# A change to a kernel

A Trainium2 kernel in Tile. Each change is traced through the code before it is run; then its result is given, and at the end why.

## The inputs

From the reference program:

~~~python
D_MODEL = 2048
BATCH = 1
SEQ = 256
DEPTH = 2
DIFF_HEADS = 8
DIFF_HEAD_DIM = 64
DIFF_WIDTH = DIFF_HEADS * 2 * DIFF_HEAD_DIM
PARTIAL_ROPE_DIM = DIFF_HEAD_DIM // 4
MLA_HEADS = 8
MLA_Q_RANK = 512
MLA_KV_RANK = 256
MLA_NOPE_DIM = 128
MLA_ROPE_DIM = 64
MLA_V_DIM = 128
MLA_WIDTH = MLA_HEADS * MLA_V_DIM
IN_SIZES = (DIFF_WIDTH, DIFF_WIDTH, DIFF_WIDTH, MLA_Q_RANK, MLA_KV_RANK, MLA_ROPE_DIM, D_MODEL, D_MODEL)
IN_COLS = 3 * DIFF_WIDTH + MLA_Q_RANK + MLA_KV_RANK + MLA_ROPE_DIM + 2 * D_MODEL
D_FF = -((-8 * D_MODEL) // (3 * 256)) * 256
PLE_DIM = 256
ROPE_THETA = 500000.0
Q_BLOCK = 128
NORM_EPS = 1e-6
SUBLN_EPS = 1e-5
kernel_name = 'hybrid_diffattn_mla_gated_encoder'
_drawn_inputs = setup_inputs
def setup_inputs(seed: int = 0) -> dict:
    key = jax.random.key(seed)
    ks = iter(jax.random.split(key, 32))
    f32 = jnp.float32
    def w(shape, fan_in):
        return jax.random.normal(next(ks), shape, f32) * (fan_in ** -0.5)
    def gain(shape):
        return 1.0 + 0.02 * jax.random.normal(next(ks), shape, f32)
    x = jax.random.normal(next(ks), (BATCH, SEQ, D_MODEL), f32)
    p = jax.random.normal(next(ks), (DEPTH, BATCH, SEQ, PLE_DIM), f32)
    offsets = jax.random.randint(next(ks), (BATCH, 1), 0, SEQ, dtype=jnp.int32)
    positions = jnp.arange(SEQ, dtype=jnp.int32)[None, :] + offsets
    return {
        'x': x,
        'p': p,
        'positions': positions,
        'g_mix': gain((DEPTH, D_MODEL)),
        'w_in': w((DEPTH, D_MODEL, IN_COLS), D_MODEL),
        'lambda_q1': 0.1 * jax.random.normal(next(ks), (DEPTH, DIFF_HEAD_DIM), f32),
        'lambda_k1': 0.1 * jax.random.normal(next(ks), (DEPTH, DIFF_HEAD_DIM), f32),
        'lambda_q2': 0.1 * jax.random.normal(next(ks), (DEPTH, DIFF_HEAD_DIM), f32),
        'lambda_k2': 0.1 * jax.random.normal(next(ks), (DEPTH, DIFF_HEAD_DIM), f32),
        'g_subln': gain((DEPTH, 2 * DIFF_HEAD_DIM)),
        'g_q_latent': gain((DEPTH, MLA_Q_RANK)),
        'w_q_up': w((DEPTH, MLA_Q_RANK, MLA_HEADS * (MLA_NOPE_DIM + MLA_ROPE_DIM)), MLA_Q_RANK),
        'g_kv_latent': gain((DEPTH, MLA_KV_RANK)),
        'w_kv_up': w((DEPTH, MLA_KV_RANK, MLA_HEADS * (MLA_NOPE_DIM + MLA_V_DIM)), MLA_KV_RANK),
        'w_branch_diff': w((DEPTH, DIFF_WIDTH, D_MODEL), DIFF_WIDTH),
        'w_branch_mla': w((DEPTH, MLA_WIDTH, D_MODEL), MLA_WIDTH),
        'w_out': w((DEPTH, D_MODEL, D_MODEL), D_MODEL),
        'g_ffn': gain((DEPTH, D_MODEL)),
        'w_gate_up': w((DEPTH, D_MODEL, 2 * D_FF), D_MODEL),
        'w_down': w((DEPTH, D_FF, D_MODEL), D_FF),
        'w_ple_in': w((DEPTH, PLE_DIM, D_MODEL), PLE_DIM),
        'g_ple': gain((DEPTH, D_MODEL)),
        'w_ple_gate': w((DEPTH, D_MODEL, D_MODEL), D_MODEL),
        'g_final': gain((D_MODEL,)),
    }
def setup_inputs(seed=0):
    import zlib
    import numpy as np
    out = dict(_drawn_inputs(seed))
    spreads = {}
    factors = {'g_mix': 3.196,
     'g_subln': 5.048,
     'g_q_latent': 8.0,
     'g_kv_latent': 8.0,
     'g_ffn': 3.364,
     'g_ple': 153.422,
     'g_final': 23.891}
    for name, (base, spread) in spreads.items():
        noise = np.random.default_rng([zlib.crc32(name.encode()), seed]).standard_normal(out[name].shape)
        drawn = base * np.exp(spread * noise) if base else spread * noise
        out[name] = jnp.asarray(drawn.astype(out[name].dtype))
    for name, factor in factors.items():
        out[name] = (out[name] * factor).astype(out[name].dtype)
    return out
~~~

## The kernel

This version passes the check below. Parts that the changes do not touch are left out, as marked.

~~~python
import itertools
import math
from contextlib import ExitStack
import numpy as np
import concourse.bass as bass
import concourse.tile as tile
from concourse import mybir
from concourse._compat import with_exitstack
from concourse.masks import make_identity
F32 = mybir.dt.float32
F32R = mybir.dt.float32r
I32 = mybir.dt.int32
AF = mybir.ActivationFunctionType
ALU = mybir.AluOpType
AX = mybir.AxisListType
P = 128
T = 256
DM = 2048
NC = DM // P
DEPTH = 2
DH = 8
MH = 8
QR = 512
KVR = 256
DFF = 5632
NF = DFF // P
PLE = 256
THETA = 500000.0
EPS = 1e-6
SUB_EPS = 1e-5
MLA_SCALE = (128 + 64) ** -0.5
FF_PARTS = ((0, 14), (14, 28), (28, 44))
PT = 8
W_BUFS = 4
WARM = 8
BOTH = 14
PAD = 96 - 64 - 8
STEP = 48
GAPS = {("fa", 0): (8, 0), ("fc", 0): (48, 0), ("fa", 7): (0, 16)}
KR_GAP = 56
DIFF_SCALE = 0.125
NARROW_AT = 4
FIRST = 7
LATE = 3
PLACES = {24: ["N0"], 59: ["S0", "N1"], 112: ["S1", "T0"], 124: ["O0"], 148: ["S2", "T1"], 160: ["O1"], 176: ["S3", "T2"], 188: ["O2"], 210: ["S4", "T3"], 222: ["O3"], 234: ["S5", "T4"],
          240: ["O4"], 256: ["R0", "T5"], 268: ["S6", "O5"], 297: ["S7", "T6", "F0"], 337: ["O6", "T7"], 361: ["O7"], 416: ["S8"], 424: ["F4"], 428: ["F5"],
          432: ["F6", "S9"], 438: ["F7", "T8"], 480: ["S10", "T9"], 495: ["O9"]}
NO_SYNC = mybir.DependencyInfo(mybir.DependencyClass.NoSync, mybir.DependencyReason.DATA)
TWO_PI = 2.0 * math.pi
C1 = 6.28125
C2 = float(np.float32(math.floor((TWO_PI - C1) * 2.0**20) / 2.0**20))
C3 = float(np.float32(TWO_PI - C1 - C2))
ROUND = 12582912.0
PI_IN = float(np.nextafter(np.float32(math.pi), np.float32(0)))
@with_exitstack
def encoder(ctx, tc, x, p, positions, cols, lams, wq, wk, wv, wcq, wckv, wkr, wga, wgb,
            w_q_up, w_kn, w_v, w_bd, w_bm, w_out, w_gate, w_up, w_down, w_pin, w_pg, rope_c, out):
    nc = tc.nc
    V, A, PE = nc.vector, nc.scalar, nc.tensor
    PSUM = bass.MemoryType.PSUM
    pool = lambda name, bufs=1, **k: ctx.enter_context(tc.tile_pool(name=name, bufs=bufs, **k))
    const = pool("const")
    wts = pool("wts")
    tmp = pool("tmp")
    stat = pool("stat")
    ps_mm = pool("ps_mm", 4, space=PSUM)
    ps_s = pool("ps_s", 2, space=PSUM)
    ps_at = pool("ps_at", 2, space=PSUM)
    def scratch(tag, bufs, n=T):
        return tmp.tile([P, n], F32, tag=tag, name=tag, bufs=bufs)
    def bank(ps=ps_at, tag="at", name="at", shape=(P, 2 * T)):
        return ps.tile(list(shape), F32, tag=tag, name=name)
    def tt(o, a, b, op):
        return V.tensor_tensor(out=o, in0=a, in1=b, op=op)
    def stt(o, a, s, b, op0, op1):
        return V.scalar_tensor_tensor(out=o, in0=a, scalar=s, in1=b, op0=op0, op1=op1)
    def ts(o, a, s1, s2, op0, op1=ALU.bypass):
        return V.tensor_scalar(out=o, in0=a, scalar1=s1, scalar2=s2, op0=op0, op1=op1)
    ua = [const.tile([P, 2 * T], F32R, name=f"ua{j}") for j in range(NC)]
    ub = [const.tile([P, 2 * T], F32R, name=f"ub{j}") for j in range(NC)]
    def slot(name):
        def at(j, dt=F32):
            before, behind = GAPS.get((name, j), (0, 0))
            t = const.tile([P, before + 2 * T + behind], dt, tag=f"{name}{j}", name=f"{name}{j}")
            return t[:, before : before + 2 * T].rearrange("p (c t) -> p c t", c=2)
        return at
    fa, fb, fc = slot("fa"), slot("fb"), slot("fc")
    def operand(t):
        return t.rearrange("p c t -> p (c t)")
    xT = const.tile([P, NC, T], F32, name="xT")
    gcol = const.tile([P, cols.shape[1] + PAD], F32, name="gcol")[:, : cols.shape[1]]
    rc = const.tile([P, rope_c.shape[1]], F32, name="rc")
    nc.scalar.dma_start(gcol, cols)
    off = {}
    at = 0
    for name, n in COLS:
        off[name] = at
        at += n
    def g(name, i=0):
        return gcol[:, off[name] + i : off[name] + i + 1]
    ident = const.tile([P, P], F32, name="ident")
    make_identity(nc, ident)
    ones_r = const.tile([P, P], F32R, name="ones")
    ones = ones_r.bitcast(F32)
    V.memset(ones, 1.0)
    times = const.tile([P, 6], F32, name="times")
    for k, value in enumerate((4.0 / DM, -4.0 / DM, 4.0 * EPS, -4.0 * EPS, -0.5)):
        nc.gpsimd.memset(times[:, k : k + 1], value)
    halves = rc[:, 4 : 4 + P]
    aside = [fa(j) for j in range(5)]
    posi = aside[0][:, 0, :].bitcast(I32)
    posf = aside[0][:, 1, :]
    got = []
    def tables():
        V.tensor_copy(posf, posi)
        for i, name in enumerate("pm"):
# ... lines 117 to 127 left out
            cs = const.tile([P, T], F32, name="cos_" + name)
            sn = const.tile([P, T], F32, name="sin_" + name)
# ... lines 130 to 134 left out
    neg_lam = const.tile([P, DEPTH], F32, name="neg_lam")
    gsub = const.tile([P, DEPTH], F32, name="gsub")
    lam_s = const.tile([P, DEPTH, 2], F32, name="lam_s")
    lam_in = tmp.tile([P, 2, T], F32, tag="E", name="lam_in", bufs=2).rearrange("p l (f d) -> p l f d", f=4)
    def small_loads():
        for o, i in (
            (rc, rope_c),
            (posi, positions.to_broadcast([P, T])),
            (lam_in, lams.to_broadcast([P, DEPTH * 256]).rearrange("p (l f d) -> p l f d", l=DEPTH, f=4)),
        ):
            tc.keep_in_program_order(nc.sync.dma_start(o, i))
    def lambdas():
        prs = fb(2)
        for i in range(DEPTH):
            lam_init = 0.8 - 0.6 * math.exp(-0.3 * i)
            pr = prs[:, i, :128].rearrange("p (f d) -> p f d", f=2)
            tt(pr, lam_in[:, i, 0:2, :], lam_in[:, i, 2:4, :], ALU.mult)
            V.tensor_reduce(out=lam_s[:, i, :], in_=pr, axis=AX.X, op=ALU.add)
            A.activation(lam_s[:, i, :], lam_s[:, i, :], AF.Exp)
            tt(neg_lam[:, i : i + 1], lam_s[:, i, 1:2], lam_s[:, i, 0:1], ALU.subtract)
            ts(neg_lam[:, i : i + 1], neg_lam[:, i : i + 1], -lam_init, None, ALU.add)
            ts(gsub[:, i : i + 1], g("g_subln", i), 1.0 - lam_init, None, ALU.mult)
    def piece(src, n, high=0, low=0):
        w = wts.tile([P, PT * P], F32, tag="w32", name="w32", bufs=W_BUFS)
        lo = wts.tile([P, PT * P + 64], F32R, tag="wlo", name="wlo", bufs=3)[:, low : low + PT * P]
        if not step:
            step.append(wts.tile([P, STEP], F32, tag="step", name="step", bufs=1))
            nc.gpsimd.memset(step[0], 0.0)
        hi = wts.tile([P, PT * P + 64], F32R, tag="whi", name="whi", bufs=3)[:, high : high + PT * P]
# ... lines 164 to 170 left out
        for k in range(len(srcs)):
            s = slice(k * m, (k + 1) * m)
            last_split[:] = A.activation(hi[:, s], w[:, s], AF.Copy), tt(lo[:, s], w[:, s], hi[:, s].bitcast(F32), ALU.subtract)
        if chores:
            with after_splits():
                chores.pop(0)()
        return hi, lo
    def squared(c):
        for j in range(c // 2, c // 2 + 2):
            sq0.append(fb(j))
            A.activation(sq0[j], xT[:, 2 * j : 2 * j + 2, :], AF.Square)
            if j:
                tt(sq0[0], sq0[0], sq0[j], ALU.add)
    last_split, last_mm, chores, sq0, step, blocks, ordered, recent, late = [], [], [], [], [], [], [], [], []
    narrow_first = []
    def after_splits():
        stack = ExitStack()
        for i in last_split:
            stack.enter_context(tc.issue_after(i.ins))
        return stack
    def emit(acc, hi, lo, at, us, first, last, inside=None):
        for j, u in enumerate(us):
            s, start, stop = slice((at + j) * P, (at + j + 1) * P), first and j == 0, last and j == len(us) - 1
            lead = PE.matmul(acc, hi[:, s], u, start=start, stop=False)
            if inside and inside[0] == j:
                with tc.issue_after(lead.ins):
                    inside[1]()
            rest = PE.matmul(acc[:, T:], lo[:, s], u[:, :T], start=False, stop=stop)
            if blocks:
                behind(lead.ins, blocks[-1][1])
                behind(rest.ins, lead.ins)
            if ordered:
                blocks.append((lead.ins, rest.ins))
            if late and j == LATE:
                pair_, = late
                behind(pair_[0], recent[0][1])
                behind(pair_[1], pair_[0])
                behind(lead.ins, pair_[1])
                late.clear()
            recent[:] = [(lead.ins, rest.ins)]
            if inside and inside[0] == j:
                tc.keep_in_program_order(rest)
    def product(src, us, inside=None, new=False):
        acc = bank(ps_mm, "mm", "mm")
        n = len(us)
        for a in range(0, n, PT):
            m = min(PT, n - a)
            hi, lo = piece(src[:, a * P : (a + m) * P], m)
            emit(acc, hi, lo, 0, us[a : a + m], a == 0, a + m == n, inside and (inside[0] - a, inside[1]))
        if new:
            late[:] = recent
        return acc
    def pair(src, us):
        n = len(us)
        hi, lo = piece(src.rearrange("n p m -> p n m"), 2 * n)
        for j in range(2):
            acc = bank(ps_mm, "mm", "mm")
            emit(acc, hi, lo, j * n, us, True, True)
            yield acc
    def joined(acc, o=None):
        t = scratch("join", 3)
        A.activation(t, acc[:, T:], AF.Copy)
        o = scratch("a", 4) if o is None else o
        tt(o, acc[:, :T], t, ALU.add)
        return o
    def split(u, src, gain=None):
        hi, lo = u[:, :T], u[:, T:]
        if gain is None:
            return A.activation(hi, src, AF.Copy), tt(lo, src, hi.bitcast(F32), ALU.subtract)
        return A.activation(hi, src, AF.Copy, scale=gain), stt(lo, src, gain, hi.bitcast(F32), ALU.mult, ALU.subtract)
    def rsqrt(src, n, eps, width):
        v, y, a = (stat.tile([P, 2 * DH], F32, tag="r" + s, name="r" + s, bufs=2)[:, :width] for s in "vya")
        ts(v, src, 1.0 / n, eps, ALU.mult, ALU.add)
        ts(y.bitcast(I32), v.bitcast(I32), -0.5, 1597463007.0, ALU.mult, ALU.add)
        for _ in range(3):
            stt(a, y, -0.5, y, ALU.mult, ALU.mult)
            tt(a, a, v, ALU.mult)
            stt(y, a, 1.5, y, ALU.add, ALU.mult)
        return y
    def rsqrt_column(src, y, tag):
        c = stat.tile([P, 2], F32, tag="c" + tag, name="c" + tag, bufs=1)
        z = stat.tile([P, 1], F32, tag="z" + tag, name="z" + tag, bufs=1)
        h = stat.tile([P, 1], F32, tag="h" + tag, name="h" + tag, bufs=1)
        yield stt(c, times[:, :2], src, times[:, 2:4], ALU.mult, ALU.add)
        yield nc.gpsimd.tensor_tensor(out=z, in0=c[:, 0:1], in1=times[:, 4:5], op=ALU.pow)
        yield stt(h, z, c[:, 1:2], z, ALU.mult, ALU.mult)
        yield stt(y, h, 3.0, z, ALU.add, ALU.mult)
    def square_into(acc, src, first):
        if first:
            A.activation(acc, src, AF.Square)
        else:
            sq = scratch("sq", 2)
            A.activation(sq, src, AF.Square)
            tt(acc, acc, sq, ALU.add)
    def in_parts(sums):
        u = stat.tile([P, 2 * T], F32R, tag="sums", name="sums", bufs=1)
        split(u, sums)
        return u
    def row_norm(u, together=False):
        s = bank()
        for j in range(2):
            i = PE.matmul(s[:, :T], ones_r, u[:, j * T : (j + 1) * T], start=j == 0, stop=j == 1)
            if together:
                tc.keep_in_program_order(i)
        v, a = (scratch("sh", 2) for _ in range(2))
        y = stat.tile([P, T], F32, tag="row", name="row", bufs=2)
        ts(v, s[:, :T], 1.0 / DM, EPS, ALU.mult, ALU.add)
# ... lines 278 to 283 left out
    def column(row):
        t = scratch("sh", 2)
        c = stat.tile([P, 2], F32, tag="rcol", name="rcol", bufs=1)
        for b in range(2):
            tt(t[:, b * P : (b + 1) * P], row[:, b * P : (b + 1) * P], ident, ALU.mult)
        V.tensor_reduce(out=c, in_=t.rearrange("p (b t) -> p b t", b=2), axis=AX.X, op=ALU.add)
        return c
    def norm(sums, n):
        s = bank()
        for j, a in enumerate(sums):
            for b in range(2):
                PE.matmul(s[:, b : b + 1], a[:, b * P : (b + 1) * P], ones[:, 0:1], start=j + b == 0, stop=j + b == len(sums))
        return rsqrt(s[:, 0:2], n, EPS, 2)
    def spread(col, behind):
        s, group = bank(), []
        for b in range(2):
            i = PE.matmul(s[:, b * P : (b + 1) * P], col[:, b : b + 1].to_broadcast([P, P]), ident, start=b == 0, stop=b == 1)
            group.append(i.ins)
            if behind:
                tc.keep_in_program_order(i)
        groups["N"].append(group)
        row = stat.tile([P, T], F32, tag="row", name="row", bufs=2)
        i = A.activation(row, s[:, :T], AF.Copy)
        if behind:
            with tc.issue_after(i.ins):
                A.activation(stat.tile([P, 2], F32, tag="table", name="table", bufs=1), ones[:, 0:2], AF.Exp)
        return row
    def normed(sums, *products):
        rows, parts = [], in_parts(sums)
        inside = (), (2, lambda: rows.append(row_norm(parts, True))), None
        got = [joined(product(w, us, i, i is inside[0])) for (w, us), i in zip(products, inside)]
        return rows[0], got
    def squares():
        return stat.tile([P, T], F32, tag="ssq", name="ssq", bufs=2)
    def stream(us, gain):
        acc = squares()
        def add(c):
            split(us[c], xT[:, c, :], g(gain, c))
            square_into(acc, xT[:, c, :], c == 0)
        return acc, add
    def accumulate(n, acc):
        tt(xT[:, n, :], xT[:, n, :], acc[:, :T], ALU.add)
        tt(xT[:, n, :], xT[:, n, :], acc[:, T:], ALU.add)
    krs = [const.tile([P, gap + 2 * T], F32R, name=f"kr{j}")[:, gap:] for j, gap in enumerate((KR_GAP, 0))]
    for t in krs:
        nc.gpsimd.memset(t.bitcast(F32), 0.0)
    def halves_of_pair():
        rows = [slice(64 * j, 64 * j + 64) for j in range(2)]
        return [(rows[j], rows[1 - j], slice(j * T, (j + 1) * T)) for j in range(2)]
    def twice(o, a, scale=1.0):
        A.activation(o.rearrange("p (h t) -> p h t", h=2), a.rearrange("p (h t) -> p h t", h=1).to_broadcast([P, 2, T]), AF.Copy, scale=scale)
        return halves_of_pair()
    def stacked(o, a, scale=None):
        for s, other, t in twice(o, a, scale or 1.0):
            if scale is None:
                tt(o[other, t], a[s], o[s, t].bitcast(F32), ALU.subtract)
            else:
                stt(o[other, t], a[s], scale, o[s, t].bitcast(F32), ALU.mult, ALU.subtract)
    def cleared(rest):
        for _, other, t in halves_of_pair():
            nc.gpsimd.memset(rest[other, t].bitcast(F32), 0.0)
    def mirrored(o, rest, a):
        for s, other, t in twice(o, a):
            tt(rest[s, t], a[s], o[s, t].bitcast(F32), ALU.subtract)
            A.activation(o[other, t], o[s, t].bitcast(F32), AF.Copy)
    def rotated(a, c_, s_, o=None):
        if o is None:
            r = bank()[:, :T]
            groups["R"].append([PE.matmul(r, halves, a, start=True, stop=True).ins])
        else:
            r = a
        t = scratch("sh", 2)
        V.stream_shuffle(t, r, SWAP16)
        tt(t, t, s_, ALU.mult)
        tt(a, r, c_, ALU.mult)
        tt(a, a, t, ALU.add)
        if o is None:
            hi, rest = krs
            A.activation(hi[:, :T], a, AF.Copy)
            for j in range(2):
                s, t = slice(64 * j, 64 * j + 64), slice(j * T, (j + 1) * T)
                tt(rest[s, t], a[s], hi[s, :T].bitcast(F32), ALU.subtract)
        else:
            stacked(o, a)
    def narrow(src, us):
        acc = bank(ps_mm, "mm", "mm")
        w = wts.tile([P, PT * P], F32, tag="w32", name="w32", bufs=W_BUFS)
        nc.sync.dma_start(w, src)
        w = w.rearrange("p (c m) -> p c m", m=64)
        for a in range(0, NC, PT):
            both = wts.tile([P, PT * P + 64], F32R, tag="whi", name="whi", bufs=3)[:, : PT * P]
            hi, lo = (both.rearrange("p (c f m) -> p c f m", f=2, m=64)[:, :, f, :] for f in range(2))
            part = w[:, a : a + PT, :]
            A.activation(hi, part, AF.Copy)
            tt(lo, part, hi.bitcast(F32), ALU.subtract)
            for j in range(PT):
                i = PE.matmul(acc, both[:, j * P : (j + 1) * P], us[a + j], start=a + j == 0, stop=a + j == NC - 1)
                if a + j == 0:
                    narrow_first[:] = [i.ins]
        return acc
    def three(q, k):
        return [(q[:, :T], k[:, T:]), (q[:, T:], k[:, :T]), (q[:, :T], k[:, :T])]
    def scores(*maps):
# ... lines 387 to 390 left out
        for j, b in steps_:
            for S, pairs in reversed(list(zip(Ss, maps))):
                q, k = pairs[j]
                one = len(maps) == 1
                start, stop = j == 0 and (one or b == 0), j == len(pairs) - 1 and (one or b == 1)
                group.append(PE.matmul(S[:, b, :], q[:, b * P : (b + 1) * P], k, start=start, stop=stop).ins)
        groups["S"].append(group)
        return Ss
    def exps(S, E, scale=1.0):
        nm, sm, rs = (stat.tile([P, 2], F32, tag=t, name=t, bufs=4) for t in ("nm", "sm", "rsum"))
        V.tensor_reduce(out=nm, in_=S, axis=AX.X, op=ALU.max, negate=True)
        if scale != 1.0:
            ts(nm, nm, scale, None, ALU.mult)
        for b in range(2):
            last_exp[0] = first = A.activation(E[:, b, :], S[:, b, :], AF.Exp, bias=nm[:, b : b + 1], scale=scale, accum_out=sm[:, b : b + 1])
            if not first_exp:
                first_exp.append(first.ins)
        V.reciprocal(out=rs, in_=sm)
        return rs
    def turned(W, parts=False):
        tp, group = bank(shape=(P, 2, T)), []
        for kb in range(2):
            for b in range(2):
                group.append(PE.transpose(tp[:, kb, b * P : (b + 1) * P], W[:, b, kb * P : (kb + 1) * P], ident).ins)
        groups["T"].append(group)
        if len(step) == 1:
            step.append(tmp.tile([P, 16], F32, tag="gap", name="gap", bufs=1))
            nc.gpsimd.memset(step[1], 0.0)
        wt = [tmp.tile([P, 2, T], F32R if parts else F32, tag="wt", name="wt", bufs=4) for _ in range(1 + parts)]
        A.activation(wt[0], tp, AF.Copy)
        if not parts:
            return wt[0]
        tt(wt[1], tp, wt[0].bitcast(F32), ALU.subtract)
        return wt
    def head(vals, kb, h):
        return vals[:, kb, h // 4, (h % 4) * P : (h % 4 + 1) * P]
    def weights(tag="E", dt=F32):
        return tmp.tile([P, 2, T], dt, tag=tag, name=tag, bufs=2)
    groups = {k: [] for k in "NSTOFR"}
    def behind(late, early):
        tc.add_manual_dep(late, early.name, NO_SYNC, reason="order of matmuls")
    def place(block, names):
        lead, rest = blocks[block]
        parts = [lead, *(i for name in names for i in groups[name[0]][int(name[1:])])]
        for early, late in zip(parts, parts[1:]):
            behind(late, early)
        behind(rest, parts[-1])
        behind(blocks[block + 1][0], parts[-1])
    last_exp = [None]
    first_exp = []
    SWAP16 = [(j + 16) % 32 for j in range(32)]
    ROPE16 = [(j + 8) if j < 8 else (j - 8) if j < 16 else j for j in range(32)]
    def first_chunk(into, u, hi, lo):
        for parts in (((hi, 0), (hi, T)), ((lo, 0),)):
            for b in range(2):
                for w, t in parts:
                    tc.keep_in_program_order(PE.matmul(into[b], u[:, t + b * P : t + (b + 1) * P], w, start=w is hi and t == 0, stop=False))
    def values(src, us, load=None):
        vals = stat.tile([P, 2, 2, 512], F32, tag="vals", name="vals", bufs=1)
        n = len(us)
        order = [(half, a, 2) for half in range(2) for a in range(0, n, 2)]
        if load:
            order = [(None, a, 1) for a in range(BOTH)] + [(half, BOTH, n - BOTH) for half in range(2)]
        banks = {}
        for half, a, m in order:
            if a == 0:
                for k in (0, 1) if half is None else (half,):
                    banks[k] = [bank(ps_mm, "mm", "mmv") for _ in range(2)]
            if load and not half:
                load(a, m)
            if half is None:
                hi, lo = piece([src[k][:, a * 512 : (a + 1) * 512] for k in range(2)], 8, 32, 16)
            else:
                hi, lo = piece(src[half][:, a * 512 : (a + m) * 512], 4 * m, 32, 16)
            for j in range(2 if half is None else m):
                k, c = (j, a) if half is None else (half, a + j)
                s = slice(j * 512, (j + 1) * 512)
                if load and c == 0:
                    first_chunk(banks[k], us[0], hi[:, s], lo[:, s])
                    continue
                for b in range(2):
                    xh = us[c][:, b * P : (b + 1) * P]
                    xl = us[c][:, T + b * P : T + (b + 1) * P]
                    PE.matmul(banks[k][b], xh, hi[:, s], start=c == 0, stop=False)
                    PE.matmul(banks[k][b], xl, hi[:, s], start=False, stop=False)
                    last_mm[:] = [PE.matmul(banks[k][b], xh, lo[:, s], start=False, stop=c == n - 1)]
            if half or a + m < n:
                yield
            if a + m == n:
                for b in range(2):
                    A.activation(vals[:, b, half, :], banks[half][b], AF.Copy)
                if not half:
                    yield vals
    A.activation(lam_s[:, 0, :], ones[:, 0:2], AF.Copy)
    warm = bank()
    preset = nc.const_aps.tensor(1.0, [P, P], F32)
    for _ in range(WARM):
        PE.matmul(warm[:, :P], preset, preset, start=True, stop=True)
    def load(c, m):
        tc.keep_in_program_order(nc.sync.dma_start(xT[:, c : c + m, :], x[:, c : c + m, :]))
        for j in range(c, c + m):
            split(ua[j], xT[:, j, :], g("g_mix0", j))
        if c == 0:
            tc.keep_in_program_order(V.memset(xT[:, 2, 0:1], 0.0))
    making, chunk = tables(), [0]
    for L in range(DEPTH):
        steps = values(wv[L], ua, None if L else load)
        for vd in steps:
            if L == 0:
                at = chunk[0]
                chunk[0] += 1
                if at == 3:
                    small_loads()
                if at < BOTH:
                    with after_splits():
                        if at % 4 == 3:
                            squared(at - 3)
                        elif at > 4:
                            next(making, None)
                    continue
                with after_splits():
                    squared(NC - 4)
                    tt(sq0[0][:, 0, :], sq0[0][:, 0, :], sq0[0][:, 1, :], ALU.add)
                    parts_ = in_parts(sq0[0][:, 0, :])
                    next(steps)
                    R = row_norm(parts_)
                    rcol = column(R)
                    for _ in making:
                        pass
                    lambdas()
                cos_p, sin_p, cos_m, sin_m = got
                break
            if L:
                parts_ = in_parts(acc)
                next(steps)
                R = row_norm(parts_)
                next(steps)
                rcol = column(R)
                break
        for v in steps:
            vd = vd if v is None else v
        for b in range(2):
            ts(vd[:, b], vd[:, b], rcol[:, b : b + 1], None, ALU.mult)
        cr, sr, crm, srm = (t[:, j, :] for t in (fc(0), fc(1)) for j in range(2))
        for o, t in ((cr, cos_p), (sr, sin_p), (crm, cos_m), (srm, sin_m)):
            tt(o, t, R, ALU.mult)
        qk = [(operand(fa(h, F32R)), ub[NC - 2 + h % 2], ub[h]) for h in range(DH)]
        for _, _, rest in qk:
            cleared(rest)
        def queries_keys(h, *inside):
            for which, w in enumerate((wq, wk)):
                a = joined(product(w[L, h], ua, inside=inside[which] if inside else None))
                if h == 2 and not which:
                    behind(first_exp[0], last_split[0].ins)
                sh = scratch("sh", 2)
                V.stream_shuffle(sh, a, ROPE16)
                tt(sh, sh, sr, ALU.mult)
                tt(a, a, cr, ALU.mult)
                tt(a, a, sh, ALU.add)
                if which:
                    mirrored(*qk[h][1:], a)
                else:
                    stacked(qk[h][0], a, DIFF_SCALE)
        cq, ckv = ub[8:12], ub[12:14]
        qn, kn, qr = [], [], ub[14:]
        def latent(us, w, raws):
            ss = squares()
            for c in range(len(us)):
                tt(raws[c], joined(product(w[L, c], ua)), R, ALU.mult)
                square_into(ss, raws[c], c == 0)
            return ss
        def latent_norm(us, gain, raws, col, behind=False):
            rl = spread(col, behind)
            for c in range(len(us)):
                stt(raws[c], raws[c], g(f"{gain}{L}", c), rl, ALU.mult, ALU.mult)
                split(us[c], raws[c])
        def keys_up(n):
            for acc in pair(w_kn[L, n : n + 2], ckv):
                kn.append(operand(fb(len(kn), F32R)))
                split(kn[-1], joined(acc))
        def queries_up(n):
            for acc in pair(w_q_up[L, n : n + 2], cq):
                if n < MH:
                    qn.append(operand(fa(len(qn), F32R)))
                    split(qn[-1], joined(acc))
                else:
                    if n > MH:
                        qr.append(operand(fc(len(qr) - 2, F32R)))
                    at = qr[len(qr) - 1] if n > MH else qr[ropes[0]]
                    rotated(joined(acc), cos_m, sin_m, at)
                    ropes[0] += 1
        ropes = [0]
        raws = [t[:, m, :] for t in (fb(5), fb(6), fb(7)) for m in range(2)]
        rq, rkv = raws[:4], raws[4:]
        skv = latent(ckv, wckv, rkv)
        sq = latent(cq, wcq, rq)
        lcols = []
        def norm_and_latent(sq):
            lcols.append(norm([sq], QR))
            latent_norm(ckv, "g_kv_latent", rkv, lcols[0], True)
        first_exp.clear()
        ordered.append(L)
        for group in groups.values():
            group.clear()
        queries_keys(0, (8, lambda: lcols.append(norm([skv], KVR))), (8, lambda: norm_and_latent(sq)))
        queries_keys(1, None, (11, lambda: latent_norm(cq, "g_q_latent", rq, lcols[1])))
        def beside():
            for h in range(2, DH):
                if h < 6:
                    keys_up(2 * h - 4)
                elif h == 7:
                    rotated(joined(narrow(wkr[L], ua)), crm, srm)
                yield
                queries_keys(h)
                yield
            for n in (0, 8, 2, 10):
                if n == 8:
                    settle(0)
                gate(wga, gate_a, next(todo))
                queries_up(n)
                yield
            settle(4)
            for n in (4, 6):
                gate(wga, gate_a, next(todo))
                queries_up(n)
            gate(wga, gate_a, next(todo))
        def gate(w, store, n):
            tt(store(n), joined(product(w[L, n], ua)), R, ALU.mult)
        def gate_a(n):
            if n < FIRST:
                return gate_tile(n)
            if n % 2 == 0 or n == FIRST:
                gas.append(fa(n // 2))
            return gas[-1][:, n % 2, :]
        def gate_tile(n):
            if n == len(early):
                early.append(scratch("sq", 2) if n < 2 else scratch("sig", 2) if n < 4 else stat.tile([P, T], F32, tag=f"early{n}", name=f"early{n}", bufs=1))
            return early[n]
        def gate_b(n):
            if n % 2 == 0:
                gbs.append(fb(n // 2))
            return gbs[n // 2][:, n % 2, :]
        gas, gbs, early = [], [], []
        todo = iter(range(2 * NC))
        def fill_gate():
            n = next(todo)
            gate(*((wga, gate_a, n) if n < NC else (wgb, gate_b, n - NC)))
        def sigmoid(sg):
            si = A.activation(sg, sg, AF.Sigmoid)
            tc.add_manual_dep(si.ins, last_exp[0].ins.name, NO_SYNC, reason="one change of tables")
        fill = beside()
        od, ods = [], ub[:8]
        ssd = stat.tile([P, 2 * DH], F32, tag="ssd", name="ssd", bufs=1)
        def diff_weights(h):
            q, k, rest = qk[h]
            E = [weights(), weights("E1")]
            cuts = [slice(c * T, (c + 1) * T) for c in range(2)]
            r = [exps(S, e) for S, e in zip(scores(*([(q[:, t], k[:, t]), (q[:, t], rest[:, t])] for t in cuts)), E)]
            ts(r[1], r[1], neg_lam[:, L : L + 1], None, ALU.mult)
            for b in range(2):
                A.activation(E[0][:, b, :], E[0][:, b, :], AF.Copy, scale=r[0][:, b : b + 1])
                stt(E[0][:, b, :], E[1][:, b, :], r[1][:, b : b + 1], E[0][:, b, :], ALU.mult, ALU.add)
            return E[0]
        def diff_out(h, W):
            wt = turned(W)
            yield
            o, group = bank(), []
            for b in range(2):
                for kb in range(2):
                    group.append(PE.matmul(o[:, b * P : (b + 1) * P], wt[:, kb, b * P : (b + 1) * P], head(vd, kb, h), start=kb == 0, stop=kb == 1).ins)
            groups["O"].append(group)
            f = fa(h)
            od.append(f[:, 0, :])
            A.activation(od[h], o[:, :T], AF.Copy)
            for b in range(2):
                A.activation(f[:, 1, :P], od[h][:, b * P : (b + 1) * P], AF.Square, accum_out=ssd[:, 2 * h + b : 2 * h + b + 1])
        def settle(h0):
            rd = rsqrt(ssd[:, 2 * h0 : 2 * h0 + 8], P, SUB_EPS, 8)
            for h in range(h0, h0 + 4):
                t, group = bank(), []
                for b in range(2):
                    o, j = od[h][:, b * P : (b + 1) * P], 2 * (h - h0) + b
                    A.activation(o, o, AF.Copy, scale=rd[:, j : j + 1])
                    group.append(PE.transpose(t[:, b * P : (b + 1) * P], o, ident).ins)
                groups["F"].append(group)
                split(ods[h], t[:, :T], gsub[:, L : L + 1])
        def pipelined(weigh, put, heads, step):
            W = weigh(0)
            for h in range(heads):
                step()
                nxt = weigh(h + 1) if h + 1 < heads else None
                out = put(h, W)
                next(out)
                step()
                next(out, None)
                W = nxt
        pipelined(diff_weights, diff_out, DH, lambda: next(fill, None))
        for _ in fill:
            pass
        vm, = (v for v in values(w_v[L], ckv) if v is not None)
        oms = ub[8:]
        def mla_weights(h):
            E = weights()
            t = slice(h % 2 * T, (h % 2 + 1) * T)
            S, = scores(three(qn[h], kn[h]) + [(qr[h // 2][:, t], krs[1][:, t]), (qr[h // 2][:, t], krs[0][:, :T])])
            r = exps(S, E, MLA_SCALE)
            for b in range(2):
                ts(E[:, b, :], E[:, b, :], r[:, b : b + 1], None, ALU.mult)
            return E
        def mla_out(h, W):
            v = head(vm, slice(None), h)
            vs = weights("E1", F32R)
            vh, vl = vs[:, :, :P], vs[:, :, P:]
            A.activation(vh, v, AF.Copy)
            tt(vl, v, vh.bitcast(F32), ALU.subtract)
            wh, wl = turned(W, True)
            yield
            o, group = bank(), []
            for kb in range(2):
                for j, (a, b) in enumerate(((vh, wh), (vh, wl), (vl, wh))):
                    group.append(PE.matmul(o[:, :T], a[:, kb, :], b[:, kb, :], start=kb + j == 0, stop=kb + j == 3).ins)
            groups["O"].append(group)
            split(oms[h], o[:, :T])
        pipelined(mla_weights, mla_out, MH, fill_gate)
        for block, names in PLACES.items():
            place(block, names)
        behind(narrow_first[0], groups["T"][NARROW_AT][-1])
        ordered.clear()
        blocks.clear()
        for n in todo:
            gate(wgb, gate_b, n - NC)
        ms, merged = ua, []
        for n in range(NC):
            ga = early[n] if n < FIRST else gas[n // 2 - FIRST // 2][:, n % 2, :]
            gb = gbs[n // 2][:, n % 2, :]
            with ExitStack() as stack:
                if n > 1:
                    stack.enter_context(tc.issue_after(merged[n - 2].ins))
                sigmoid(ga)
                sigmoid(gb)
            yd = joined(product(w_bd[L, n], ods))
            tt(yd, yd, ga, ALU.mult)
            ym = joined(product(w_bm[L, n], oms, new=n == 0))
            tt(ym, ym, gb, ALU.mult)
            tt(yd, yd, ym, ALU.add)
            merged.append(split(ms[n], yd)[0])
        acc, add = stream(ub, f"g_ffn{L}")
        for n in range(NC):
# ... lines 739 to 741 left out
        pT, es = ua[14:], []
        raw = fb(0)
        nc.scalar.dma_start(raw, p[L])
        for c in range(2):
            split(pT[c], raw[:, c, :])
        for part, (f0, f1) in enumerate(FF_PARTS):
            for f in range(f0, f1):
                a = pre.pop(0) if pre else joined(product(w_gate[L, f], ub))
                tt(a, a, R, ALU.mult)
                s = scratch("sig", 2)
                A.activation(s, a, AF.Sigmoid)
                tt(a, a, s, ALU.mult)
# ... lines 754 to 770 left out
        if final:
            acc = squares()
            def add(n):
                square_into(acc, xT[:, n, :], n == 0)
                A.activation(xT[:, n, :], xT[:, n, :], AF.Copy, scale=g("g_final", n))
        else:
            acc, add = stream(ua, f"g_mix{L + 1}")
        for n in range(NC - 2 * final):
            a = pre.pop(0) if pre else joined(product(w_pg[L, n], ub))
            tt(a, a, R, ALU.mult)
            s = scratch("sig", 2)
            A.activation(s, a, AF.Sigmoid)
            tt(s, s, es[n // 2][:, n % 2, :], ALU.mult)
            tt(xT[:, n, :], xT[:, n, :], s, ALU.add)
            add(n)
    def halves_of(t):
        return t.rearrange("p (h t) -> p h t", h=2)
# ... lines 788 to 790 left out
    def matmul(*args, **kw):
        return tc.keep_in_program_order(PE.matmul(*args, **kw))
    for n in ends:
        parts[n] = [piece(w_pg[L, n][:, a * P : (a + PT) * P], PT) for a in (0, PT)]
        m = banks[n, 0] = bank(ps_mm, "mm", "mm")
        for j, u in enumerate(ub):
            w, (hi, lo) = slice(j % PT * P, (j % PT + 1) * P), parts[n][j // PT]
            if j < whole[n]:
                matmul(m, hi[:, w], u, start=j == 0, stop=False)
            else:
                matmul(halves_of(m)[:, :, :P], hi[:, w], halves_of(u)[:, :, :P], start=False, stop=False)
            matmul(m[:, T:], lo[:, w], u[:, :T], start=False, stop=j == NC - 1)
    for n in ends:
        m = banks[n, 1] = bank(ps_mm, "mm", "mm")
        for j in range(whole[n], NC):
            w = slice(j % PT * P, (j % PT + 1) * P)
            matmul(halves_of(m[:, :T]), parts[n][j // PT][0][:, w], halves_of(ub[j])[:, :, P:], start=j == whole[n], stop=j == NC - 1)
        tiles_[n] = [scratch(tag, bufs) for tag, bufs in (("join", 3), ("a", 4), ("sig", 2))]
    gains = []
    sqs = [scratch("sq", 2) for _ in range(2)]
    cols_ = [stat.tile([P, 1], F32, tag=f"fin{b}", name=f"fin{b}", bufs=1) for b in range(2)]
    def features(n, b):
# ... lines 813 to 816 left out
        if b == 0:
            A.activation(rest if first else rest[:, :P], m[:, T:] if first else m[:, T : 3 * P], AF.Copy)
            if first:
                yield tt(rest, m[:, :T], rest, ALU.add)
# ... lines 821 to 832 left out
        if b == 0 and not first:
            with tc.issue_after(sigmoid_.ins):
                A.activation(rest[:, P:], m[:, 3 * P :], AF.Copy)
        yield tt(s, s, es[n // 2][:, n % 2, t], ALU.mult)
        x_ = xT[:, n, t]
        i = tt(x_, x_, s, ALU.add)
        A.activation(sqs[b][:, n % 2 * P : (n % 2 + 1) * P], x_, AF.Square)
        gains.append(A.activation(x_, x_, AF.Copy, scale=g("g_final", n)))
        yield i
    def transposed(b, q, into, c0=0, c1=4):
        for c in range(c0, c1):
            tc.keep_in_program_order(PE.transpose(into[:, c * P : (c + 1) * P], xT[:, 4 * q + c, b * P : (b + 1) * P], ident))
        return into
    def factors(b):
        s = bank()
        for j, a in enumerate((acc[:, b * P : (b + 1) * P], sqs[b][:, :P], sqs[b][:, P:])):
            matmul(s[:, 0:1], a, ones[:, 0:1], start=j == 0, stop=j == 2)
        return rsqrt_column(s[:, 0:1], cols_[b], f"fin{b}")
    def scaled(o, src, col, engine):
        if engine is A:
            return A.activation(o, src, AF.Copy, scale=col)
        return ts(o, src, col, None, ALU.mult)
    def rows():
        return wts.tile([P, PT * P], F32, tag="w32", name="w32", bufs=W_BUFS)
    def store(b, q, o):
        tc.keep_in_program_order(nc.sync.dma_start(out[b, :, q * 2 * T : (q + 2) * 2 * T], o))
    def S_bank():
        return operand(bank(ps_s, "S", "S", (P, 2, T)))
    def mm_bank():
        return bank(ps_mm, "mm", "mm")
    def steps(which, n):
        for _ in range(n):
            tc.keep_in_program_order(next(which))
    for _ in features(NC - 2, 0):
        pass
# ... lines 868 to 879 left out
    left, right = slice(0, 2 * T), slice(2 * T, 4 * T)
    with tc.issue_after(gains[-1].ins):
        for j in range(2):
            scaled(parts_[j][:, left], t0[2 * j], cols_[0], A)
# ... lines 884 to 892 left out
COLS = [("g_mix0", 16), ("g_mix1", 16), ("g_ffn0", 16), ("g_ffn1", 16), ("g_ple0", 16), ("g_ple1", 16), ("g_final", 16),
        ("g_q_latent0", 4), ("g_q_latent1", 4), ("g_kv_latent0", 2), ("g_kv_latent1", 2), ("g_subln", 2)]
LATENT_ORDER = [q // 32 * 16 + q % 16 + q % 32 // 16 * 32 for q in range(64)]
# ... lines 896 to 909 left out
def tiles(w):
    d, k, n = w.shape
    w = w.reshape(d, k // P, P, n // P, P).transpose(0, 3, 2, 1, 4)
    return np.ascontiguousarray(w).reshape(d, n // P, P, k)
def wide(w):
    d, k, n = w.shape
    w = w.reshape(d, k // P, P, n // 512, 512).transpose(0, 3, 2, 1, 4)
    return np.ascontiguousarray(w).reshape(d, n // 512, P, k // P * 512)
def columns(v):
    return v.reshape(-1, P).T
def laid_out(a):
# ... lines 921 to 925 left out
    kv = a["w_kv_up"].reshape(DEPTH, KVR, MH, 256)
    flat = lambda w: w.reshape(w.shape[0], w.shape[1], -1)
    named = {f"{n}{i}": a[n][i] for n in ("g_mix", "g_ffn", "g_ple", "g_q_latent", "g_kv_latent") for i in range(DEPTH)}
    named["g_final"] = a["g_final"]
    named["g_subln"] = a["g_subln"]
    return {
# ... lines 932 to 934 left out
        "cols": np.ascontiguousarray(np.concatenate([columns(named[n]) for n, _ in COLS], axis=1)),
        "lams": np.ascontiguousarray(np.stack([a["lambda_q1"], a["lambda_q2"], a["lambda_k1"], a["lambda_k2"]], axis=1).reshape(1, -1)),
        "wq": tiles(z[0]), "wk": tiles(z[1]), "wv": wide(z[2]), "wcq": tiles(z[3]), "wckv": tiles(z[4]),
        "wkr": np.ascontiguousarray(z[5][:, :, LATENT_ORDER].reshape(DEPTH, NC, P, 64).transpose(0, 2, 1, 3)).reshape(DEPTH, P, NC * 64), "wga": tiles(z[6]), "wgb": tiles(z[7]),
        "w_q_up": tiles(np.concatenate([flat(up[..., :128]), flat(up[..., 128:][..., LATENT_ORDER])], axis=2)),
        "w_kn": tiles(flat(kv[..., :128])), "w_v": wide(flat(kv[..., 128:])),
# ... lines 941 to 945 left out
def kernel(**inputs):
    import concourse.bacc as bacc
    from concourse.bass_utils import run_bass_kernel_spmd
    nc = bacc.Bacc("TRN2", target_bir_lowering=False, num_devices=1, dynamic_dma_scratch_size=8192)
    arrays, args = {}, []
    for name, a in laid_out(inputs).items():
        arrays[f"in_{name}"] = a
        args.append(nc.dram_tensor(f"in_{name}", a.shape, mybir.dt.from_np(a.dtype), kind="ExternalInput").ap())
    args.append(nc.dram_tensor("out_y", (2, P, DM), F32, kind="ExternalOutput").ap())
    with tile.TileContext(nc, schedule_with_timeline_sim=True) as tc:
        encoder(tc, *args)
    r = run_bass_kernel_spmd(nc, [arrays], core_ids=[0])
# ... lines 958 to 960 left out
~~~

## The check

Each version is built for the chip and then run in the instruction-level simulator with its race detector on. The run must end, and the outputs must be finite and agree with the reference within bounds. A version can fail by a data race, a semaphore race, a deadlock, NaN or inf, wrong values, a read of memory that it has not written, or a refusal by the build. The simulator fills memory that was never written with NaN and refuses most reads of bytes that still belong to an earlier tile. Tile gives a tile its slot at its first write; tiles of one tag take their slots in the order in which the code first writes them, while other ready work may be reordered; a deadlock over slots is found when the kernel is built.

## Change 1, to the kernel above

~~~diff
--- before.py
+++ after.py
@@ -42,8 +42,8 @@
 NARROW_AT = 4
 FIRST = 7
 LATE = 3
-PLACES = {24: ["N0"], 59: ["S0", "N1"], 112: ["S1", "T0"], 124: ["O0"], 148: ["S2", "T1"], 160: ["O1"], 176: ["S3", "T2"], 188: ["O2"], 210: ["S4", "T3"], 222: ["O3"], 234: ["S5", "T4"],
-          240: ["O4"], 256: ["R0", "T5"], 268: ["S6", "O5"], 297: ["S7", "T6", "F0"], 337: ["O6", "T7"], 361: ["O7"], 416: ["S8"], 424: ["F4"], 428: ["F5"],
+PLACES = {24: ["N0"], 59: ["S0", "N1"], 112: ["S1", "T0"], 124: ["O0"], 148: ["S2", "T1"], 160: ["O1"], 180: ["S3", "T2"], 192: ["O2"], 210: ["S4", "T3"], 222: ["O3"], 234: ["S5", "T4"],
+          240: ["O4"], 256: ["R0", "T5"], 268: ["S6", "O5"], 302: ["S7", "T6", "F0"], 337: ["O6", "T7"], 361: ["O7"], 416: ["S8"], 424: ["F4"], 428: ["F5"],
           432: ["F6", "S9"], 438: ["F7", "T8"], 480: ["S10", "T9"], 495: ["O9"]}
 NO_SYNC = mybir.DependencyInfo(mybir.DependencyClass.NoSync, mybir.DependencyReason.DATA)
 TWO_PI = 2.0 * math.pi
@@ -560,7 +560,8 @@
                 square_into(ss, raws[c], c == 0)
             return ss
         def latent_norm(us, gain, raws, col, behind=False):
-            rl = spread(col, behind)
+            normalized(us, gain, raws, spread(col, behind))
+        def normalized(us, gain, raws, rl):
             for c in range(len(us)):
                 stt(raws[c], raws[c], g(f"{gain}{L}", c), rl, ALU.mult, ALU.mult)
                 split(us[c], raws[c])
@@ -580,11 +581,11 @@
                     rotated(joined(acc), cos_m, sin_m, at)
                     ropes[0] += 1
         ropes = [0]
-        raws = [t[:, m, :] for t in (fb(5), fb(6), fb(7)) for m in range(2)]
-        rq, rkv = raws[:4], raws[4:]
+        rkv = [fb(7)[:, m, :] for m in range(2)]
+        rq = [t[:, T:].bitcast(F32) for t in cq]
         skv = latent(ckv, wckv, rkv)
         sq = latent(cq, wcq, rq)
-        lcols = []
+        lcols, lrows = [], []
         def norm_and_latent(sq):
             lcols.append(norm([sq], QR))
             latent_norm(ckv, "g_kv_latent", rkv, lcols[0], True)
@@ -593,7 +594,7 @@
         for group in groups.values():
             group.clear()
         queries_keys(0, (8, lambda: lcols.append(norm([skv], KVR))), (8, lambda: norm_and_latent(sq)))
-        queries_keys(1, None, (11, lambda: latent_norm(cq, "g_q_latent", rq, lcols[1])))
+        queries_keys(1, None, (11, lambda: normalized(cq, "g_q_latent", rq, spread(lcols[1], False))))
         def beside():
             for h in range(2, DH):
                 if h < 6:
@@ -605,9 +606,11 @@
                 yield
             for n in (0, 8, 2, 10):
                 if n == 8:
-                    settle(0)
+                    settle(0, pieces)
                 gate(wga, gate_a, next(todo))
+                pieces = [last_split[0].ins]
                 queries_up(n)
+                pieces.append(last_split[0].ins)
                 yield
             settle(4)
             for n in (4, 6):
@@ -664,13 +667,16 @@
             A.activation(od[h], o[:, :T], AF.Copy)
             for b in range(2):
                 A.activation(f[:, 1, :P], od[h][:, b * P : (b + 1) * P], AF.Square, accum_out=ssd[:, 2 * h + b : 2 * h + b + 1])
-        def settle(h0):
+        def settle(h0, pieces=()):
             rd = rsqrt(ssd[:, 2 * h0 : 2 * h0 + 8], P, SUB_EPS, 8)
             for h in range(h0, h0 + 4):
                 t, group = bank(), []
                 for b in range(2):
                     o, j = od[h][:, b * P : (b + 1) * P], 2 * (h - h0) + b
-                    A.activation(o, o, AF.Copy, scale=rd[:, j : j + 1])
+                    with ExitStack() as stack:
+                        if pieces:
+                            stack.enter_context(tc.issue_after(pieces[(h - h0) // 2]))
+                        A.activation(o, o, AF.Copy, scale=rd[:, j : j + 1])
                     group.append(PE.transpose(t[:, b * P : (b + 1) * P], o, ident).ins)
                 groups["F"].append(group)
                 split(ods[h], t[:, :T], gsub[:, L : L + 1])
~~~

### Trace

1. The diff, in order.
 - `PLACES`: key 176 (`S3`, `T2`) becomes 180, 188 (`O2`) becomes 192, 297 (`S7`, `T6`, `F0`) becomes 302. Only the order of matmul groups on the tensor queue is touched.
 - `latent_norm` is cut in two; a new `normalized(us, gain, raws, rl)` takes the row.
 - `rkv` becomes `[fb(7)[:, m, :] for m in range(2)]` (tag `fb7`, pool `const`), and `rq` becomes the second halves of `cq = ub[8:12]`, bitcast to F32. Tags `fb5` and `fb6` lose their raw tiles.
 - `lrows` is added; the head 1 lambda calls `normalized(..., spread(lcols[1], False))`.
 - `beside` collects `pieces` and passes them to `settle(0, pieces)`.
 - `settle` wraps its scaling activation in `issue_after(pieces[(h - h0) // 2])`.

2. `PLACES`, with blocks counted from `ordered.append(L)`. A 16-chunk product gives 16 blocks, so `queries_keys` gives 32: head 0 is 0-31, head 1 is 32-63. `keys_up` gives 2 banks × 2 = 4 blocks. Head 2 is 64-67 then 68-99; head 3 is 100-103 then 104-135; head 4 is 136-139 then 140-171; head 5 is 172-175 then 176-207; head 6 is 208-239; head 7 is 240-271. The gate for `n = 0` is 272-287, `queries_up(0)` is 288-295, and the gate for `n = 8` is 296-311.

3. Can the moved groups meet a block that they themselves feed? `S3` reads head 3's operands, finished at block 135, and 180 lies after that. `O2` at 192 comes before `S4` at 210. `S7` needs head 7, finished at 271, and 302 lies after it. `F0` comes from `settle(0)`, which needs `od` of heads 0-3. The last of these is `O3` at 222, before 302. The keys stay increasing (160, 180, 192, 210; 268, 302, 337). This closes without a cycle.

4. `pieces`. At `n = 0` the branch `if n == 8` is not taken, so `pieces` is unbound but unread; then `pieces = [last_split[0].ins]` after the gate, and a second entry after `queries_up(0)`. At `n = 8`, `settle(0, pieces)` uses index `(h - 0) // 2`, giving 0, 0, 1, 1 for heads 0 to 3: in range. Both entries are ScalarE `A.activation(hi...)` instructions traced earlier, and the wrapped instruction is a ScalarE activation.
 Could this close a ring with `F0` at 302? The split named by `pieces[0]` belongs to the gate at 272-287 and `pieces[1]` to the pair at 288-295, both before 302. `settle(4)` passes an empty tuple and adds nothing. No ring.

5. `rq` in `ub[8:12]`. The operands of `qk` in `ub` are `ub[h]` for h = 0-7 and `ub[14]`, `ub[15]`, and `ckv` is `ub[12:14]`, so `ub[8]` to `ub[11]` are not held by another live value here. In `latent`, `tt(raws[c], joined(...), R, ALU.mult)` writes 256 F32 columns at `[T:]`, and the square reads them afterwards. The writer precedes every reader.

6. Is the in-place split safe? `split(cq[c], raws[c])` runs `A.activation(hi, src, AF.Copy)` into `[:, :T]`, disjoint from the source, then `tt(lo, src, hi.bitcast(F32), ALU.subtract)` with `lo` and `src` the same 256 columns. Each element is read and written at its own address. The Trainium skill's page on VectorE warns about a partial overlap in the two-port modes; here the overlap is exact, and `tensor_tensor` has no two-port mode. The activation reads `src` before `lo` overwrites it, an ordinary write-after-read that Tile tracks across engines. The final writer of `lo` writes F32R, as the matmul expects. The values are those of the old form.

7. `rkv`. The old line was `[t[:, m, :] for t in (fb(5), fb(6), fb(7)) for m in range(2)]`: the tuple is built once, so each `fb(j)` runs once and both halves view one tile. The new line is `[fb(7)[:, m, :] for m in range(2)]`. How many tiles does it make? The call sits in the element expression and is evaluated for m = 0 and again for m = 1. `at(j)` does `t = const.tile([...], dt, tag=f"{name}{j}", ...)` with no cache. So there are two tiles: X, whose half 0 is `rkv[0]`, and Y, whose half 1 is `rkv[1]`. Both carry tag `fb7` in `const = pool("const")`, whose default is `bufs=1`.

8. The lifetimes of X and Y, by hand. `latent(ckv, wckv, rkv)`, trip c = 0: `tt(raws[0], ...)` is X's first write, so X takes the one `fb7` slot; `square_into(ss, raws[0], True)` reads it. Trip c = 1: `tt(raws[1], ...)` is Y's first write and needs the same slot. The slot is free only after every accessor of X.
 X's later accessors are in `normalized(ckv, ...)` at c = 0: `stt(raws[0], raws[0], g(...), rl, ...)` and `split(us[0], raws[0])`, traced much later through `norm_and_latent`.

9. Can X's late accessors run before Y's first write? They need `rl`, which is `spread(lcols[0], True)`. `lcols[0]` is `norm([skv], KVR)`, and `skv` is the `ss` into which `square_into(ss, raws[1], False)` adds the square of Y. That square needs Y's first write. The ring is: Y's write waits for X's release, the release for the `stt` on `rkv[0]`, the `stt` for the row, the row for `skv`, and `skv` for Y. No reordering of ready work can open it, since every other link is a true data dependency.

10. Could it surface instead as a read of another tile's data? X still has recorded accessors ahead, and a release depends on all of them, so Y never receives the slot while X is live. The outcome is a stall over slots found during the build, already at L = 0.

11. The remaining places. `lrows` is unused. The index `lcols[1]` is filled by `norm_and_latent` in head 0's second product, before head 1's lambda, and `spread` still appends to `groups["N"]` in the same order (`N0`, `N1`). `keys_up` still takes `fb(0)` to `fb(7)`; dropping raws from `fb5` and `fb6` only frees them sooner. No other fault appears.

12. Weighing. The moved places, the issue-after edges and the in-place use of `ub[8:12]` all close. The doubled `fb(7)` call gives two tiles simultaneously live in a one-slot tag, with the older one's last reads depending on the younger one's first write. This holds on every schedule and is met at build time. The forecast is a deadlock over the `fb7` slot.

Verdict before the run: it deadlocks (chance of passing: 4 in 100).

### Result

The version deadlocked.

~~~text
DeadlockException: Deadlock detected!
Tile fb7_664 (needed by I-766, InstTensorTensor from kernel.py::74) is waiting for a slot of tag 'fb7' (without tag= or offset=, a tile's tag is its name) of pool 'const' (bufs=1); all of that tag's slots are held by fb7_663.
Tile whi_1147 (needed by I-1149, InstActivation from kernel.py::173) is waiting for a slot of tag 'whi' (without tag= or offset=, a tile's tag is its name) of pool 'wts' (bufs=3); all of that tag's slots are held by whi_1006, whi_1058, whi_1080.
Tile w32_1309 (needed by I-1312, InstDMACopy from kernel.py::170) is waiting for a slot of tag 'w32' (without tag= or offset=, a tile's tag is its name) of pool 'wts' (bufs=4); all of that tag's slots are held by w32_1145, w32_1167, w32_1202, w32_1224.
If the tiles on a line above must be live at the same time, raise bufs= for their tag or give some of them another tag.
  line 961, in kernel: with tile.TileContext(nc, schedule_with_timeline_sim=True) as tc:
~~~

## Trying a fix

Steps 7 to 9 of the trace found this fault: `fb(7)` runs once per `m`, so `fb7_664`, first written by I-766 (the `tt` helper), waits for the single slot (`bufs=1`) held by `fb7_663`. The repair tried here supplies one tile for both halves of `rkv`.

~~~diff
--- before.py
+++ after.py
@@ -582,5 +582,5 @@
                     ropes[0] += 1
         ropes = [0]
-        rkv = [fb(7)[:, m, :] for m in range(2)]
+        rkv = [t[:, m, :] for t in (fb(7),) for m in range(2)]
         rq = [t[:, T:].bitcast(F32) for t in cq]
         skv = latent(ckv, wckv, rkv)
~~~

`fb(7)` is now evaluated once per layer, so both halves of `rkv` lie in one tile and no second `fb7` tile stands between `skv` and its own row. No space or slot is added. The `whi` and `w32` lines should go with the ring, as they wait behind it. What remains is a second fault hidden so far, in the moved `PLACES`, the `settle` edges or `rq` in `ub[8:12]`; recounted, each closes, so a pass is likely. Chance of passing: 90 in 100.

The patched version was refused by the build.

~~~text
DOES NOT COMPILE: [INTERNAL_ERROR] [NCC_INLA001] Unhandled exception with message: === BIR verification failed ===
Reason: Instruction output is consumed by FP32r matmult I-2505 but is not rounded to FP32r
Instruction: I-819
Opcode: TensorTensor
Instruction Source: (TensorTensor: I-819)Source Kernel "kernel:"File "kernel.py",line 74
Output index: 0
Argument AP:
Access Pattern: [[512,128],[1,256]]
Offset: 256
Memory Location: {ub8_100}@SB<0,57472>(128x2048)#Internal DebugInfo: <ub8_100||[128, 512]>
[cut]
~~~

### A second try, on top of the first

The first fault is gone: no slot message remains, and a fault it hid now shows. The build refuses I-819, a TensorTensor from line 74 (`tt`) that writes 256 columns at offset 256 of `ub8_100`, because FP32r matmul I-2505 consumes that location and the output is not rounded to FP32r. `rq` views `cq[c][:, T:]` through `bitcast(F32)`, and `latent` writes the raw latent there; `cq[0]` is `ub[8]`. The `rq` line set it off. Rounding the raw value is no cure, since `split` needs its low bits for `lo`, and the in-place `stt` has the same fault. A repair must supply plain F32 storage, live until `normalized` has run, for all four halves. `fb(5)` and `fb(6)`, each called once, supply it without new space; `ub[8:12]` then receive only the outputs of `split`.

~~~diff
--- before.py
+++ after.py
@@ -583,5 +583,5 @@
         ropes = [0]
         rkv = [t[:, m, :] for t in (fb(7),) for m in range(2)]
-        rq = [t[:, T:].bitcast(F32) for t in cq]
+        rq = [t[:, m, :] for t in (fb(5), fb(6)) for m in range(2)]
         skv = latent(ckv, wckv, rkv)
         sq = latent(cq, wcq, rq)
~~~

All raw latents return to F32 tiles, one tile per tag, so the `tt` and `stt` outputs no longer lie in memory that an FP32r matmul reads. `keys_up(4)` writes `fb5` only at `kn[5]`, after `normalized` in head 1, and no total grows. The storage matches the version that passed. The moved places, the split of `latent_norm` and the edges in `settle` stay; a ring or race among them is the remaining risk, and a small one. Chance of passing: 93 in 100.

The patched version passed the check.

The run confirms the two patches together, not on a chip. The first patch alone got past the slots and was refused by the build; the second was tried only on top of it. Both faults are cured without added order. Given up is the `rq` storage in `ub[8:12]`: `fb5` and `fb6` hold raw latents again, so the raw latents are stored as before the change, and its moved places, the split of `latent_norm` and the edges in `settle` remain. Try 1's "each closes" is false: `rq` was refused. Try 2's "no longer lie in memory that an FP32r matmul reads" holds for tiles only; `fb5` and `fb6` later hold `kn[5]` and `kn[6]`.

## Why change 1 failed

Two views share a tile only if the call that makes it runs once: `slot` has no cache and `pool("const")` gives one slot per tag. Before the change the tuple `(fb(5), fb(6), fb(7))` was built once, outside the loop over `m`.

The second rule comes from the build's refusal: it can refuse an FP32r matmul's operand for an earlier, unrounded arithmetic output into the same tile, even though `split` later overwrites those columns with F32R. Before the change the raw latents lay in F32 tiles of their own, and `split` alone carried them into `cq` as `hi` and `lo`.

On a chip. The build stops while the instructions are being ordered, so no program exists and nothing reaches a chip.

The trace in hindsight. Step 7 decided the first fault, by asking how often `fb(7)` is evaluated; steps 8 and 9 closed the ring through `skv`, and step 10 placed it at the build. The count of blocks in step 2 holds. The build's refusal after the first patch shows what steps 6 and 12 missed: step 6 looked at the values and at the final writer of `lo`, where the build also objects to the raw `tt` before it. So "all close" in step 12 is wrong for the in-place use, and "No other fault appears" in step 11 is wrong too. The patched version moves `rq` out of `cq`, so the in-place values of step 6 were never simulated. The moved places and the edges in `settle` passed with it.

To carry over. When a comprehension over views of a tile is rewritten, count how often the call that makes the tile is evaluated. Two tiles of a one-slot tag deadlock if the older one's last reader depends on the younger one's first write. When F32 scratch is moved into an FP32r matmul operand, check the earlier writers of that tile for rounding as well as the last.
